# A change to a kernel

A Trainium2 kernel in Tile for eight cores. Each change is traced through the code before it is run; then its result is given, and at the end why.

## The inputs

From the reference program:

~~~python
D_MODEL = 1024
BATCH = 1
SEQ = 512
DEPTH = 2
HEAD_DIM = 64
N_SB_HEADS = 12
SB_WIDTH = N_SB_HEADS * HEAD_DIM
N_MEM_HEADS = 4
MEM_WIDTH = N_MEM_HEADS * HEAD_DIM
MEM_TOKENS = 256
MIX_WIDTH = SB_WIDTH + MEM_WIDTH
POOL_WINDOWS = (2, 4, 8, 16)
N_POOL_GROUPS = len(POOL_WINDOWS)
POOL_WIDTH = SB_WIDTH
POOL_GROUP = POOL_WIDTH // N_POOL_GROUPS
D_FF = -(-8 * D_MODEL // (3 * 256)) * 256
SB_BLOCK = 128
N_A_LAYERS = DEPTH // 2
N_B_LAYERS = DEPTH - N_A_LAYERS
EPS = 1e-6
kernel_name = "yoco_pool_stickbreak_hybrid"
_drawn_inputs = setup_float32
def setup_float32(seed: int = 0) -> dict:
    key = jax.random.key(0)
    ks = jax.random.split(key, 24)
    f32 = jnp.float32
    out_gain = (2.0 * DEPTH) ** -0.5
    def w(k, shape, fan_in, gain=1.0):
        return jax.random.normal(k, shape, f32) * (gain * fan_in ** -0.5)
    def g(k, shape):
        return 1.0 + 0.05 * jax.random.normal(k, shape, f32)
    na, nb = N_A_LAYERS, N_B_LAYERS
    return {
        "x": jax.random.normal(ks[0], (BATCH, SEQ, D_MODEL), f32),
        "mem": jax.random.normal(ks[1], (BATCH, MEM_TOKENS, D_MODEL), f32),
        "mem_norm": g(ks[2], (D_MODEL,)),
        "a_norm_mix": g(ks[3], (na, D_MODEL)),
        "a_w_in": w(ks[4], (na, D_MODEL, MIX_WIDTH), D_MODEL),
        "a_w_group": w(ks[5], (na, N_POOL_GROUPS, POOL_GROUP, POOL_GROUP), POOL_GROUP),
        "a_scale": g(ks[6], (na, POOL_WIDTH)),
        "a_w_mem_kv": w(ks[7], (na, D_MODEL, 2 * MEM_WIDTH), D_MODEL),
        "a_w_out": w(ks[8], (na, MIX_WIDTH, D_MODEL), MIX_WIDTH, out_gain),
        "a_norm_ffn": g(ks[9], (na, D_MODEL)),
        "a_w_gu": w(ks[10], (na, D_MODEL, 2 * D_FF), D_MODEL),
        "a_w_down": w(ks[11], (na, D_FF, D_MODEL), D_FF, out_gain),
        "kv_norm": g(ks[12], (D_MODEL,)),
        "w_kv": w(ks[13], (D_MODEL, 2 * SB_WIDTH), D_MODEL),
        "b_norm_mix": g(ks[14], (nb, D_MODEL)),
        "b_w_q": w(ks[15], (nb, D_MODEL, MIX_WIDTH), D_MODEL),
        "b_w_mem_kv": w(ks[16], (nb, D_MODEL, 2 * MEM_WIDTH), D_MODEL),
        "b_w_out": w(ks[17], (nb, MIX_WIDTH, D_MODEL), MIX_WIDTH, out_gain),
        "b_norm_ffn": g(ks[18], (nb, D_MODEL)),
        "b_w_gu": w(ks[19], (nb, D_MODEL, 2 * D_FF), D_MODEL),
        "b_w_down": w(ks[20], (nb, D_FF, D_MODEL), D_FF, out_gain),
        "final_norm": g(ks[21], (D_MODEL,)),
    }
def setup_float32(seed=0):
    import zlib
    import numpy as np
    out = dict(_drawn_inputs(seed))
    spreads = {}
    factors = {'mem_norm': 8.0,
     'a_norm_mix': 3.14,
     'a_scale': 2.838,
     'a_norm_ffn': 2.81,
     'kv_norm': 4.167,
     'b_norm_mix': 8.0,
     'b_norm_ffn': 3.206}
    for name, (base, spread) in spreads.items():
        noise = np.random.default_rng([zlib.crc32(name.encode()), seed]).standard_normal(out[name].shape)
        drawn = base * np.exp(spread * noise) if base else spread * noise
        out[name] = __import__('jax').numpy.asarray(drawn.astype(out[name].dtype))
    for name, factor in factors.items():
        out[name] = (out[name] * factor).astype(out[name].dtype)
    return out
def setup_inputs():
    return {k: jnp.asarray(v).astype(jnp.bfloat16) for k, v in setup_float32(0).items()}
~~~

## The kernel

This version passes the check below.

~~~python
import numpy as np
import ml_dtypes
from concourse import mybir
import concourse.bass as bass
BF = mybir.dt.bfloat16
F32 = mybir.dt.float32
HF = mybir.dt.float16
ALU = mybir.AluOpType
ACT = mybir.ActivationFunctionType
AXL = mybir.AxisListType
ALL = [list(range(8))]
AX = ("core_a", "core_b", "hbm")
EPS = 1e-6
NEG = -30000.0
FT = (128, 128, 96)
def input_shard_spec():
    return {"a_w_down": (None, AX, None), "b_w_down": (None, AX, None)}
def _tables():
    bf = ml_dtypes.bfloat16
    common = np.zeros((128, 512), np.float32)
    i = np.arange(128)
    common[:, 0:128] = np.eye(128)
    common[:, 128:256] = -(i[:, None] > i[None, :]).astype(np.float32)
    common[:, 256:384] = -1.0
    common[:, 384:512] = 1.0
    band = np.zeros((8, 128, 400), np.float32)
    mask = np.zeros((8, 128, 16), np.float32)
    for c in range(8):
        g, half = c // 2, c % 2
        w = 2 ** (g + 1)
        t = np.arange(256)
        pos = t + 256 * half
        cnt = np.minimum(pos + 1, w)
        full = np.zeros((272, 256), np.float32)
        for tt in range(256):
            for d in range(w):
                src = tt - d
                if pos[tt] - d >= 0:
                    full[src + 16, tt] += 1.0 / cnt[tt]
            full[tt + 16, tt] -= 1.0
        band[c, :, 0:256] = full[16:144]
        band[c, :, 256:384] = full[144:272, 128:256]
        band[c, 0:16, 384:400] = full[0:16, 0:16]
        q = 16 * c + np.arange(16)
        mask[c] = np.where(i[:, None] < q[None, :], 0.0, NEG)
    return common.astype(bf), band.astype(bf), mask.astype(bf)
def kernel(tc, ins, outs):
    nc = tc.nc
    common_np, band_np, mask_np = _tables()
    common_d = nc.inline_tensor(common_np, name="tbl_common")
    band_d = nc.inline_tensor(band_np, name="tbl_band")
    mask_d = nc.inline_tensor(mask_np, name="tbl_mask")
    V, S, PE, G = nc.vector, nc.scalar, nc.tensor, nc.gpsimd
    def after(dma, inst):
        if inst is not None:
            tc.add_manual_dep(
                dma.ins,
                inst.ins.name,
                mybir.DependencyInfo(mybir.DependencyClass.Sync, mybir.DependencyReason.DATA),
                reason="hold a load back",
            )
    with (
        tc.sbuf_pool(name="wts", bufs=1) as wp,
        tc.sbuf_pool(name="act", bufs=1) as ap,
        tc.sbuf_pool(name="tmp", bufs=2) as tp,
        tc.psum_pool(name="pb", bufs=6) as pb,
        tc.psum_pool(name="psm", bufs=2) as psm,
    ):
        S.preload_act_table_set("natural_log_exp_and_others")
        pid = nc.sync.partition_id()
        grp = pid // 2
        half = pid % 2
        ld = nc.sync.dma_start
        com = wp.tile([128, 512], BF, name="com")
        ident, tri = com[:, 0:128], com[:, 128:256]
        nones, ones = com[:, 256:384], com[:, 384:512]
        vt = wp.tile([64, 128], BF, name="vt")
        V.memset(vt[:], 0.0)
        vecs = ["a_norm_ffn", "kv_norm", "b_norm_mix", "b_norm_ffn", "final_norm"]
        fgb = wp.tile([128, 16], BF, name="fgb")
        x = ins["x"][0]
        front = wp.tile([128, 8192], BF, name="front", tag="wq")
        xt = [front[:, 1024 * t : 1024 * t + 1024] for t in range(2)]
        mt = [front[:, 2048 + 1024 * t : 3072 + 1024 * t] for t in range(2)]
        wkvm = front[:, 4096:6144].rearrange("p (k a n) -> p k a n", k=8, a=4)
        halo = front[0:16, 6144:7168]
        xe = front[0:64, 7168:8192]
        front2 = wp.tile([128, 8192], BF, name="front2", tag="wo")
        win = front2[:, 0:2560].rearrange("p (k n) -> p k n", k=8)
        woa = front2[:, 2560:4608].rearrange("p (t n) -> p t n", t=2)
        wg = wp.tile([96, 2, 192], BF, name="wg")
        band = wp.tile([128, 400], BF, name="band")
        mask = wp.tile([128, 16], BF, name="mask")
        gu = {}
        wd = {}
        pk = lambda w: w.rearrange("(p k) n -> p k n", k=8)
        kp = lambda w: w.rearrange("(k p) n -> p k n", p=128)
        row = lambda nm: ins[nm] if len(ins[nm].shape) == 1 else ins[nm][0]
        ld2 = nc.scalar.dma_start
        ld2(out=com[:], in_=common_d[:, :])
        for t in range(2):
            ld(out=xt[t], in_=x[bass.ds(half * 256 + 128 * t, 128), :])
        ld(out=halo, in_=x[bass.ds(half * 240, 16), :])
        for n, nm in enumerate(("mem_norm", "a_norm_mix")):
            ld2(out=fgb[:, 8 * n : 8 * n + 8], in_=row(nm).rearrange("(p k) -> p k", k=8))
        def load_mem_w(nm, o):
            src = pk(ins[f"{nm}_w_mem_kv"][0])
            for j in range(2):
                ld(out=wkvm[:, :, o + j, :], in_=src[:, :, bass.ds(grp * 64 + 256 * j, 64)])
        for t in range(2):
            off = half * 128 if t == 0 else 128 - half * 128
            ld(out=mt[t], in_=ins["mem"][0, bass.ds(off, 128), :])
        ld(out=win[:, :, 0:64], in_=pk(ins["a_w_in"][0])[:, :, bass.ds(grp * 64 + 768, 64)])
        ld(out=win[:, :, 64:320], in_=pk(ins["a_w_in"][0])[:, :, bass.ds(grp * 192, 256)])
        load_mem_w("a", 0)
        ld(out=band[:], in_=band_d[bass.ds(pid, 1), :, :].rearrange("o p n -> (o p) n"))
        ld(out=wg[:], in_=ins["a_w_group"][0, bass.ds(grp, 1), :, :].rearrange("o (t p) n -> p (o t) n", p=96))
        ld(out=vt[40:41, :], in_=ins["a_scale"][:, bass.ds(grp * 192, 128)])
        ld(out=vt[41:42, 0:64], in_=ins["a_scale"][:, bass.ds(grp * 192 + 128, 64)])
        for n, nm in enumerate(vecs):
            ld(out=vt[8 * n : 8 * n + 8, :], in_=row(nm).rearrange("(k p) -> k p", p=128))
        wo_src = ins["a_w_out"][0]
        ld(out=woa[:, 0, :], in_=wo_src[bass.ds(grp * 192, 128), :])
        ld(out=woa[0:64, 1, :], in_=wo_src[bass.ds(grp * 192 + 128, 64), :])
        ld(out=woa[64:128, 1, :], in_=wo_src[bass.ds(grp * 64 + 768, 64), :])
        for kb in range(4):
            ld(out=xe[16 * kb : 16 * kb + 16, :], in_=x[bass.ds(pid * 16 + 128 * kb, 16), :])
        def load_up(nm, dep=None, dep2=None):
            gu[nm] = wp.tile([128, 8, 2, 352], BF, name=f"gu{nm}")
            src = ins[f"{nm}_w_gu"][0].rearrange("(k p) (t n) -> p k t n", p=128, t=2)
            for k in range(8):
                after(ld(out=gu[nm][:, k], in_=src[:, k, :, bass.ds(pid * 352, 352)]), dep if k < 4 else dep2)
        def load_down(nm, dep):
            wd[nm] = wp.tile([128, 3, 1024], BF, name=f"wd{nm}")
            ds = ins[f"{nm}_w_down"][0]
            after(ld(out=wd[nm][:, 0:2, :], in_=ds[0:256, :].rearrange("(j p) n -> p j n", p=128)), dep)
            after(ld(out=wd[nm][0:96, 2, :], in_=ds[256:352, :]), dep)
        load_mem_w("b", 2)
        load_up("a")
        ld(out=mask[:], in_=mask_d[bass.ds(pid, 1), :, :].rearrange("o p n -> (o p) n"))
        id16 = wp.tile([128, 128], HF, name="id16")
        G.tensor_copy(id16[:], ident)
        eps = wp.tile([128, 1], F32, name="eps")
        V.memset(eps[:], EPS)
        fg = wp.tile([128, 16], F32, name="fg")
        V.tensor_copy(fg[:], fgb[:])
        bc = lambda a, shape: a.unsqueeze(len(a.shape)).to_broadcast(shape)
        stat = ap.tile([128, 5], F32, name="stat")
        rst = ap.tile([128, 5], F32, name="rst")
        xT = ap.tile([128, 8, 256], HF, name="xT", tag="drecv0")
        mT = ap.tile([128, 8, 256], HF, name="mT", tag="drecv1")
        hT = ap.tile([128, 8, 16], HF, name="hT")
        def rms_rows(src, rows, col):
            junk = tp.tile([128, 1024], BF, name="junk", bufs=1)
            S.activation(junk[0:rows], src, ACT.Square, accum_out=stat[0:rows, col : col + 1])
            S.activation(rst[0:rows, col : col + 1], stat[0:rows, col : col + 1], ACT.Ln, bias=eps[0:rows], scale=1.0 / 1024)
            S.activation(rst[0:rows, col : col + 1], rst[0:rows, col : col + 1], ACT.Exp, scale=-0.5)
        def flip(src, rows):
            ps = pb.tile([128, 8, rows], BF, name="big")
            sv = src.rearrange("p (j k) -> p k j", k=8)
            for k in range(8):
                PE.transpose(ps[:, k, :], sv[:, k, :], ident[0:rows, 0:rows])
            return ps
        eng = mybir.EngineType
        region = tc.manual_schedule(engines={eng.PE, eng.Activation, eng.DVE})
        region.__enter__()
        def scaled(dst, ps, col, rows):
            V.tensor_tensor(dst, ps[:], bc(fg[:, col : col + 8], [128, 8, rows]), op=ALU.mult)
        zeros = front2[:, 4608:5120]
        V.memset(zeros, 0.0)
        def warm(n, cols=512):
            ps = pb.tile([128, 512], F32, name="big")
            for _ in range(n):
                PE.matmul(ps[:, 0:cols], zeros[:, 0:128], zeros[:, 0:cols], start=True, stop=True)
        warm(6)
        for t in range(2):
            ps = flip(xt[t], 128)
            scaled(xT[:, :, 128 * t : 128 * t + 128], ps, 8, 128)
            rms_rows(xt[t], 128, t)
        ps = flip(halo, 16)
        V.tensor_tensor(hT[:], ps[:], bc(fg[:, 8:16], [128, 8, 16]), op=ALU.mult)
        rms_rows(halo, 16, 4)
        for t in range(2):
            ps = flip(mt[t], 128)
            scaled(mT[:, :, 128 * t : 128 * t + 128], ps, 0, 128)
        rms_rows(mt[0], 128, 2)
        warm(3)
        def mem_kv(dst, o, pool, nm, t):
            ps = pool.tile([128, 128], F32, name=nm)
            for k in range(8):
                PE.matmul(
                    ps[:], mT[:, k, 128 * t : 128 * t + 128], wkvm[:, k, o : o + 2].rearrange("p a b -> p (a b)"),
                    start=k == 0, stop=k == 7,
                )
            S.activation(dst[:, t, :], ps[:], ACT.Copy, scale=rst[:, 2 + t : 3 + t])
        u = []
        kvs = ap.tile([128, 2, 128], HF, name="kvs")
        kTa = ap.tile([64, 256], HF, name="kTa")
        qT = ap.tile([64, 256], HF, name="qT")
        def project(src, rows, t, col, c0):
            ps = pb.tile([rows, 256], F32, name="big")
            for k in range(8):
                PE.matmul(ps[:, c0:256], src[:, k, :], win[:, k, c0:256], start=k == 0, stop=k == 7)
            ut = ap.tile([rows, 256], HF, name=f"u{t}")
            S.activation(ut[:, c0:256], ps[:, c0:256], ACT.Copy, scale=rst[0:rows, col : col + 1])
            u.append(ut)
        project(xT[:, :, 0:128], 128, 0, 0, 0)
        project(xT[:, :, 128:256], 128, 1, 1, 0)
        project(hT[:], 16, 2, 4, 64)
        rms_rows(mt[1], 128, 3)
        for t in range(2):
            mem_kv(kvs, 0, pb, "big", t)
            ps = psm.tile([64, 128], HF, name="sm")
            PE.transpose(ps[:], u[t][:, 0:64], id16[:])
            V.tensor_copy(qT[:, 128 * t : 128 * t + 128], ps[:])
        ps = psm.tile([64, 256], HF, name="sm")
        for t in range(2):
            PE.transpose(ps[:, 128 * t : 128 * t + 128], kvs[:, t, 0:64], id16[:])
        V.tensor_copy(kTa[:], ps[:])
        vps = psm.tile([128, 64], BF, name="sm")
        PE.transpose(vps[:], vt[:], ident[0:64, 0:64])
        gains = wp.tile([128, 64], F32, name="gains")
        V.tensor_copy(gains[:], vps[:])
        gain = {n: gains[:, 8 * j : 8 * j + 8] for j, n in enumerate(vecs)}
        slab = ap.tile([128, 2, 256], HF, name="slab")
        prT = ap.tile([128, 2, 256], HF, name="prT")
        sview = lambda a: a.rearrange("p (s b i) -> p s b i", b=2, s=8)
        pview = lambda a: a.rearrange("p (b s i) -> p s b i", b=2, s=8)
        class Softmax:
            def __init__(self, ps, scale):
                self.ps, self.scale = ps, scale
                self.mx = tp.tile([128, 1], F32, name="mx")
                self.nb = tp.tile([128, 1], F32, name="nb")
                V.tensor_reduce(self.mx[:], ps, axis=AXL.X, op=ALU.max)
                V.tensor_scalar(self.nb[:], self.mx[:], -scale, None, op0=ALU.mult)
            def exp(self):
                self.sm = tp.tile([128, 1], F32, name="smx")
                self.e = tp.tile([128, 256], F32, name="esm")
                S.activation(self.e[:], self.ps, ACT.Exp, bias=self.nb[:], scale=self.scale, accum_out=self.sm[:])
            def div(self):
                rs = tp.tile([128, 1], F32, name="rsx")
                pn = tp.tile([128, 256], HF, name="pn")
                V.reciprocal(rs[:], self.sm[:])
                V.tensor_scalar(pn[:], self.e[:], rs[:], None, op0=ALU.mult)
                return pn
        soft = []
        for t in range(2):
            ps = pb.tile([128, 256], F32, name="big")
            PE.matmul(ps[:], qT[:, 128 * t : 128 * t + 128], kTa[:], start=True, stop=True)
            soft.append(Softmax(ps[:], 0.125))
            soft[t].exp()
        pT = ap.tile([96, 2, 256], HF, name="pooledT")
        for c in range(2):
            sl = slice(64 + 96 * c, 160 + 96 * c)
            ps = pb.tile([96, 256], F32, name="big")
            PE.matmul(ps[:], u[0][:, sl], band[:, 0:256], start=True, stop=False)
            PE.matmul(ps[:, 128:256], u[1][:, sl], band[:, 256:384], start=False, stop=False)
            PE.matmul(ps[:, 0:16], u[2][:, sl], band[0:16, 384:400], start=False, stop=True)
            S.activation(pT[:, c, :], ps[:], ACT.Copy)
        pns = [soft[t].div() for t in range(2)]
        warm(2)
        for t in range(2):
            pt = psm.tile([128, 2, 128], HF, name="sm")
            for j in range(2):
                PE.transpose(pt[:, j, :], pns[t][:, 128 * j : 128 * j + 128], id16[:])
            V.tensor_copy(prT[:, :, 128 * t : 128 * t + 128], pt[:])
        for t, (d0, dn) in enumerate(((0, 128), (128, 64))):
            ps = pb.tile([dn, 256], F32, name="big")
            for c in range(2):
                PE.matmul(ps[:], wg[:, c, d0 : d0 + dn], pT[:, c, :], start=c == 0, stop=c == 1)
            S.activation(sview(slab[0:dn, t]), pview(ps[:]), ACT.Copy, scale=gains[0:dn, 40 + t : 41 + t])
        warm(2, 256)
        ps_mem = psm.tile([128, 256], F32, name="sm")
        for j in range(2):
            PE.matmul(ps_mem[64:128, :], kvs[:, j, 64:128], prT[:, j, :], start=j == 0, stop=j == 1)
        V.tensor_copy(sview(slab[64:128, 1]), pview(ps_mem[64:128, :]))
        xsend = ap.tile([128, 8, 8, 32], HF, name="xsend", tag="dsend0")
        pss = [pb.tile([128, 2, 256], F32, name="big") for _ in range(4)]
        for t in range(2):
            for m in range(8):
                PE.matmul(
                    pss[m // 2][:, m % 2, :], woa[:, t, 128 * m : 128 * m + 128], slab[:, t, :],
                    start=t == 0 and m % 2 == 0, stop=t == 1, skip_group_check=True,
                )
        def evac_send(dst, ps, m):
            o = dst[:, :, m : m + 2, :].rearrange("p s m t -> p m s t")
            i = ps.rearrange("p m (s t) -> p m s t", s=8)
            if m % 4 == 0:
                S.activation(o, i, ACT.Copy)
            else:
                V.tensor_copy(o, i)
        for m in range(0, 8, 2):
            evac_send(xsend, pss[m // 2], m)
        warm(12, 384)
        xrecv = ap.tile([128, 8, 256], HF, name="xrecv")
        with tc.collective(replica_groups=ALL, shared_outs=[xrecv[:]], sems=1, stream="M") as cc:
            inc = cc.remote_dma_broadcast_einops(
                xrecv[:], xsend.rearrange("p s m t -> p s (m t)"), remote_sem=cc.sems[0], rearrange="R p S f -> S p R f"
            )
            cc.wait_inc(cc.sems[0], inc, acquire=[xrecv[:]])
        def split(xn, nm):
            hi = ap.tile([128, 256], BF, name=f"hi{nm}", tag=f"hi{nm[-1]}")
            lo = ap.tile([128, 256], HF, name=f"lo{nm}", tag=f"lo{nm[-1]}")
            xf = xn.rearrange("p a b -> p (a b)")
            V.tensor_copy(hi[:], xf)
            V.tensor_tensor(lo[:], xf, hi[:], op=ALU.subtract)
            return hi, lo
        class Norm:
            def __init__(self, s, ps_x, gs, nm, dt=HF, keep=True):
                self.s, self.ps, self.gs, self.nm, self.dt = s, ps_x, gs, nm, dt
                self.sq = tp.tile([128, 8, 32], BF, name="sq")
                S.activation(self.sq[:], ps_x[:], ACT.Square)
                self.xg = []
                for j, g in enumerate(gs):
                    xg = tp.tile([128, 8, 32], F32, name=f"xg{j}{s}", bufs=1)
                    V.tensor_tensor(xg[:], ps_x[:], bc(gain[g], [128, 8, 32]), op=ALU.mult)
                    self.xg.append(xg)
                if keep:
                    self.xn = tp.tile([128, 8, 32], F32, name=f"xn{s}", bufs=1)
                    V.tensor_copy(self.xn[:], ps_x[:])
            def rstd(self):
                ps = psm.tile([128, 32], F32, name="sm")
                for k in range(8):
                    PE.matmul(ps[:], ones, self.sq[:, k, :], start=k == 0, stop=k == 7)
                self.r = tp.tile([128, 32], F32, name=f"r{self.s}")
                S.activation(self.r[:], ps[:], ACT.Ln, bias=eps[:], scale=1.0 / 1024)
                S.activation(self.r[:], self.r[:], ACT.Exp, scale=-0.5)
            def out(self):
                res = []
                for j, xg in enumerate(self.xg):
                    h = tp.tile([128, 8, 32], self.dt, name=f"h{self.s}{j}{self.nm}", tag=f"h{self.s}{j}")
                    V.tensor_tensor(h[:], xg[:], self.r.unsqueeze(1).to_broadcast([128, 8, 32]), op=ALU.mult)
                    res.append(h)
                return res
            def parts(self):
                return split(self.xn, f"{self.nm}{self.s}")
        def proj(ps_out, w, kslice, rhs_of_k, first):
            for k in range(8):
                mm = PE.matmul(ps_out, w[:, k, kslice], rhs_of_k(k), start=first and k == 0, stop=k == 7, skip_group_check=True)
            return mm
        def gather_h(s, h, nm):
            dst = ap.tile([128, 8, 256], HF, name=f"hall{nm}{s}", tag=f"hall{s}")
            with tc.collective(replica_groups=ALL, shared_outs=[dst[:]], sems=1, stream=s) as cc:
                inc = cc.remote_dma_broadcast_einops(
                    dst[:], h.rearrange("p k t -> p (k t)"), remote_sem=cc.sems[0], repeat="R p f -> S p R f"
                )
                cc.wait_inc(cc.sems[0], inc, acquire=[dst[:]])
            return dst
        def ffn_up(s, nm):
            actT = acts[s] = ap.tile([128, 3, 256], HF, name=f"actT{nm}{s}", tag=f"actT{s}")
            hv = hall[s].rearrange("p r (k t) -> p r k t", k=8)
            last = None
            for j, sz in enumerate(FT):
                ps = pb.tile([128, 2, 256], F32, name="big")
                for t in range(2):
                    for k in range(8):
                        mm = PE.matmul(
                            ps[0:sz, t, :], gu[nm][:, k, t, 128 * j : 128 * j + sz], hv[:, :, k, :],
                            start=k == 0 and t == 0, stop=k == 7, skip_group_check=True,
                        )
                        marks.setdefault(f"gu{nm}{s}", mm)
                    if t == 0:
                        yield
                marks[f"gu{nm}{s}{j}"] = mm
                e = tp.tile([128, 256], F32, name=f"e{s}")
                V.tensor_scalar(e[0:sz], ps[0:sz, 0, :], -40.0, None, op0=ALU.max)
                if last:
                    V.tensor_tensor(*last, op=ALU.mult)
                for f, kw in ((ACT.Exp, {"scale": -1.0}), (ACT.Ln, {"bias": 1.0}), (ACT.Exp, {"scale": -1.0})):
                    S.activation(e[0:sz], e[0:sz], f, **kw)
                g = tp.tile([128, 256], F32, name=f"g{s}")
                V.tensor_copy(g[0:sz], ps[0:sz, 0, :])
                V.tensor_tensor(g[0:sz], g[0:sz], ps[0:sz, 1, :], op=ALU.mult)
                last = (actT[0:sz, j, :], e[0:sz], g[0:sz])
                yield
            V.tensor_tensor(*last, op=ALU.mult)
            yield
        def ffn_down(s, nm):
            actT = acts[s]
            dsend = ap.tile([128, 8, 8, 32], HF, name=f"dsend{nm}{s}", tag=f"dsend{s}")
            pss = []
            def mm(m, j):
                sz = FT[j]
                PE.matmul(
                    pss[m // 2][:, m % 2, :], wd[nm][0:sz, j, 128 * m : 128 * m + 128], actT[0:sz, j, :],
                    start=j == 0 and m % 2 == 0, stop=j == 2, skip_group_check=True,
                )
            for m in range(8):
                if m % 2 == 0:
                    pss.append(pb.tile([128, 2, 256], F32, name="big"))
                for j in range(2):
                    mm(m, j)
                if m == 3:
                    yield
            yield
            for m in range(0, 8, 2):
                mm(m, 2)
                mm(m + 1, 2)
                evac_send(dsend, pss[m // 2], m)
            drecv[s] = ap.tile([128, 8, 256], HF, name=f"drecv{nm}{s}", tag=f"drecv{s}")
            with tc.collective(replica_groups=ALL, shared_outs=[drecv[s][:]], sems=1, stream=s) as cc:
                inc = cc.remote_dma_broadcast_einops(
                    drecv[s][:], dsend.rearrange("p s m t -> p s (m t)"), remote_sem=cc.sems[0], rearrange="R p S f -> S p R f"
                )
                cc.wait_inc(cc.sems[0], inc, acquire=[drecv[s][:]])
            yield
        def flat(t):
            return t.rearrange("p a b -> p (a b)")
        def fold(s, parts, res):
            ps = psm.tile([128, 8, 32], F32, name="sm")
            terms = [res[0][:], res[1][:]] + parts
            for n, t in enumerate(terms):
                mm = PE.matmul(flat(ps), id16[:] if t.dtype == HF else ident, t, start=n == 0, stop=n == len(terms) - 1)
            return ps, mm
        marks, xres, hall, drecv, acts = {}, {}, {}, {}, {}
        def stage_a(s):
            ps = psm.tile([128, 8, 32], F32, name="sm")
            for n in range(4):
                PE.matmul(flat(ps), id16[:], xrecv[:, 2 * n + s, :], start=n == 0, stop=False, skip_group_check=True)
            own = slice(32 * s, 32 * s + 32)
            for k in range(8):
                mm = PE.matmul(
                    ps[:, k, :], xe[own, 128 * k : 128 * k + 128], ident[own, own], start=False, stop=k == 7, skip_group_check=True
                )
            marks[f"x1{s}"] = mm
            yield
            n = Norm(s, ps, ["a_norm_ffn"], "A")
            n.rstd()
            yield
            (h,) = n.out()
            hall[s] = gather_h(s, h, "A")
            xres[s] = n.parts()
            yield
        wkv = wp.tile([128, 8, 1536], BF, name="wkv")
        wq = wp.tile([128, 8, 1024], BF, name="wq", tag="wq")
        wob = wp.tile([128, 8, 1024], BF, name="wob", tag="wo")
        qbd, qmb = [], []
        for s in range(2):
            t_ = ap.tile([128, 6, 2, 2, 16], HF, name=f"qbd{s}")
            V.memset(t_[:], 0.0)
            qbd.append(t_)
            t_ = ap.tile([128, 2, 2, 32], HF, name=f"qmb{s}")
            V.memset(t_[:], 0.0)
            qmb.append(t_)
        kall, vall, oBs = {}, {}, {}
        def stage_c(s):
            ps, marks[f"x2{s}"] = fold(s, [drecv[s][:, r, :] for r in range(8)], xres[s])
            n = Norm(s, ps, ["kv_norm", "b_norm_mix"], "B")
            yield
            n.rstd()
            yield
            hk, hq = n.out()
            yield
            ps = psm.tile([128, 6, 32], F32, name="sm")
            for m in range(6):
                proj(ps[:, m, :], wkv, slice(128 * m, 128 * m + 128), lambda k: hk[:, k, :], True)
            ks = ap.tile([128, 16, 2, 6], HF, name=f"ks{s}")
            S.activation(ks.rearrange("p i b m -> p m b i"), ps.rearrange("p m (b i) -> p m b i", b=2), ACT.Copy)
            kall[s] = ap.tile([128, 8, 192], HF, name=f"kall{s}")
            with tc.collective(replica_groups=ALL, shared_outs=[kall[s][:]], sems=1, stream=s) as cc:
                inc = cc.remote_dma_broadcast_einops(
                    kall[s][:], ks.rearrange("p i b m -> p (i b m)"), remote_sem=cc.sems[0], repeat="R p f -> S p R f"
                )
                cc.wait_inc(cc.sems[0], inc, acquire=[kall[s][:]])
            yield
            ps = psm.tile([128, 6, 32], F32, name="sm")
            for m in range(6):
                marks[f"v{s}"] = proj(ps[:, m, :], wkv, slice(768 + 128 * m, 896 + 128 * m), lambda k: hk[:, k, :], True)
            vT = tp.tile([128, 6, 32], HF, name=f"vT{s}")
            S.activation(vT[:], ps[:], ACT.Copy)
            yield
            ps = psm.tile([128, 8, 32], F32, name="sm")
            for m in range(8):
                marks[f"q{s}"] = proj(ps[:, m, :], wq, slice(128 * m, 128 * m + 128), lambda k: hq[:, k, :], True)
                if m == 2:
                    pv = psm.tile([32, 768], HF, name="sm")
                    for m2 in range(6):
                        PE.transpose(pv[:, 128 * m2 : 128 * m2 + 128], vT[:, m2, :], id16[:])
                    vs = ap.tile([32, 768], HF, name=f"vs{s}")
                    V.tensor_copy(vs[:], pv[:])
                    for b in range(2):
                        vall[2 * s + b] = ap.tile([128, 768], HF, name=f"vall{2 * s + b}")
                    with tc.collective(replica_groups=ALL, shared_outs=[vall[2 * s][:], vall[2 * s + 1][:]], sems=1, stream=s) as cc:
                        inc = 0
                        for b in range(2):
                            inc += cc.remote_dma_broadcast_einops(
                                vall[2 * s + b][:], vs[16 * b : 16 * b + 16, :], remote_sem=cc.sems[0], repeat="R p f -> S (R p) f"
                            )
                        cc.wait_inc(cc.sems[0], inc, acquire=[vall[2 * s][:], vall[2 * s + 1][:]])
                    yield
            for h in range(2):
                pp = slice(64 * h, 64 * h + 64)
                V.tensor_scalar(
                    qbd[s][pp, :, :, h, :], ps[pp, 0:6, :].rearrange("p m (b i) -> p m b i", b=2), 0.125, None, op0=ALU.mult
                )
                V.tensor_copy(qmb[s][pp, :, h, :], ps[pp, 6:8, :])
            xres[s] = n.parts()
            yield
        def stage_m(s):
            oBs[s] = oB = ap.tile([128, 8, 32], HF, name=f"oB{s}")
            ps = psm.tile([128, 256], F32, name="sm")
            for pr in range(2):
                PE.matmul(
                    ps[64 * pr : 64 * pr + 64, :], qmb[s][:, pr].rearrange("p a b -> p (a b)"), kTB[:, pr, :], start=True, stop=True
                )
            sf = Softmax(ps[:], 0.125)
            sf.exp()
            yield
            pn = sf.div()
            yield
            pt = psm.tile([128, 2, 128], HF, name="sm")
            for j in range(2):
                PE.transpose(pt[:, j, :], pn[:, 128 * j : 128 * j + 128], id16[:])
            pmT = tp.tile([128, 2, 128], HF, name=f"pmT{s}")
            V.tensor_copy(pmT[:], pt[:])
            yield
            ps = psm.tile([128, 2, 64], F32, name="sm")
            for pr in range(2):
                for j in range(2):
                    PE.matmul(
                        ps[:, pr, :], vB[:, j, 2 * pr : 2 * pr + 2, :].rearrange("p a b -> p (a b)"), pmT[:, j, 64 * pr : 64 * pr + 64],
                        start=j == 0, stop=j == 1,
                    )
            for h in range(2):
                pp = slice(64 * h, 64 * h + 64)
                V.tensor_copy(oB[pp, 6:8, :], ps[pp, :, 32 * h : 32 * h + 32])
            yield
        f2 = lambda a: a.rearrange("p a b c -> p (a b c)")
        def stage_d(s):
            nkb = 2 * s + 2
            zs, sps, spbs, ws = {}, {}, {}, {}
            order = list(range(nkb)) if s == 0 else [0, 1, 2, 3]
            for kb in order:
                b0 = 1 if kb == nkb - 1 else 0
                nb = 2 - b0
                z = pb.tile([128, 6, nb, 32], F32, name="big")
                kv4 = kall[kb // 2].rearrange("p r (i b m) -> p (r i) b m", m=6, b=2)
                for pr in range(6):
                    mm = PE.matmul(
                        z[:, pr].rearrange("p a b -> p (a b)"),
                        kv4[:, :, kb % 2, pr],
                        qbd[s][:, pr, b0:2].rearrange("p a b c -> p (a b c)"),
                        start=pr == 0, stop=True, skip_group_check=True,
                    )
                marks[f"z{s}{kb}"] = mm
                if kb >= 2 * s:
                    PE.matmul(
                        z[:, :, 0, :], ident, mexp.rearrange("p a b c -> p a (b c)"), start=False, stop=True, skip_group_check=True
                    )
                zs[kb] = z
                sp = tp.tile([128, 6, nb, 32], F32, name=f"sp{kb}", bufs=1)
                V.tensor_scalar(sp[:], z[:], 40.0, None, op0=ALU.min)
                S.activation(sp[:], sp[:], ACT.Exp)
                S.activation(sp[:], sp[:], ACT.Ln, bias=1.0)
                sps[kb] = sp
                yield
            for kb in order:
                sp = sps[kb]
                spb = tp.tile(list(zs[kb].shape), BF, name=f"spb{kb}", bufs=1)
                V.tensor_tensor(sp[:], sp[:], zs[kb][:], op=ALU.max)
                G.tensor_copy(spb[:], sp[:])
                spbs[kb] = spb
                yield
            for kb in reversed(order):
                z = zs[kb]
                PE.matmul(f2(z[:]), tri, f2(spbs[kb][:]), start=False, stop=True, skip_group_check=True)
                for k2 in range(kb + 1, nkb):
                    if k2 == nkb - 1:
                        PE.matmul(z[:, :, 1, :], nones, spbs[k2][:, :, 0, :], start=False, stop=True, skip_group_check=True)
                    else:
                        PE.matmul(f2(z[:]), nones, f2(spbs[k2][:]), start=False, stop=True, skip_group_check=True)
                V.tensor_tensor(sps[kb][:], z[:], sps[kb][:], op=ALU.subtract)
                w = tp.tile(list(z.shape), BF, name=f"w{kb}", bufs=1)
                S.activation(w[:], sps[kb][:], ACT.Exp)
                ws[kb] = w
                yield
            ops = psm.tile([128, 6, 2, 32], F32, name="sm")
            first = True
            for kb in reversed(order):
                b0 = 1 if kb == nkb - 1 else 0
                for pr in range(6):
                    mm = PE.matmul(
                        ops[:, pr, b0:2, :].rearrange("p a b -> p (a b)"),
                        vall[kb][:, 128 * pr : 128 * pr + 128],
                        ws[kb][:, pr].rearrange("p a b -> p (a b)"),
                        start=first, stop=kb == 0, skip_group_check=True,
                    )
                    first = False
            marks[f"pv{s}"] = mm
            oB = oBs[s]
            for h in range(2):
                pp = slice(64 * h, 64 * h + 64)
                o, i = oB[pp, 0:6, :].rearrange("p m (b i) -> p m b i", b=2), ops[pp, :, :, 16 * h : 16 * h + 16]
                V.tensor_copy(o, i)
            yield
        def stage_e(s):
            ps = psm.tile([128, 8, 32], F32, name="sm")
            for n, t in enumerate(xres[s]):
                PE.matmul(flat(ps), id16[:] if t.dtype == HF else ident, t[:], start=n == 0, stop=False, skip_group_check=True)
            for m in range(8):
                proj(ps[:, m, :], wob, slice(128 * m, 128 * m + 128), lambda k: oBs[s][:, k, :], False)
            n = Norm(s, ps, ["b_norm_ffn"], "C")
            yield
            n.rstd()
            yield
            (h,) = n.out()
            hall[s] = gather_h(s, h, "B")
            xres[s] = n.parts()
            yield
        def stage_g(s):
            ps, _ = fold(s, [drecv[s][:, r, :] for r in range(8)], xres[s])
            n = Norm(s, ps, ["final_norm"], "D", BF, False)
            yield
            n.rstd()
            (y,) = n.out()
            yield
            ps = psm.tile([32, 1024], BF, name="sm")
            for k in range(8):
                PE.transpose(ps[:, 128 * k : 128 * k + 128], y[:, k, :], ident)
            yo = ap.tile([32, 1024], BF, name=f"yo{s}")
            V.tensor_copy(yo[:], ps[:])
            ya = ap.tile([128, 2, 1024], BF, name=f"ya{s}", tag=f"hall{s}")
            with tc.collective(replica_groups=ALL, shared_outs=[ya[:]], sems=1, stream=s) as cc:
                inc = 0
                for b in range(2):
                    inc += cc.remote_dma_broadcast_einops(
                        ya[:, b, :], yo[16 * b : 16 * b + 16, :], remote_sem=cc.sems[0], repeat="R p f -> S (R p) f"
                    )
                cc.wait_inc(cc.sems[0], inc, acquire=[ya[:]])
            for b in range(2):
                kb = 2 * s + b
                ld(out=outs[0][0, 128 * kb : 128 * kb + 128, :], in_=ya[:, b, :])
            yield
        def chain(*gens):
            for g in gens:
                yield from g()
        runs = {}
        def go(seq):
            for nm in seq.split():
                if nm not in runs:
                    kind, st = nm[:-1], int(nm[-1])
                    make = {
                        "a": stage_a, "c": stage_c, "m": stage_m, "d": stage_d, "e": stage_e, "g": stage_g,
                        "upa": lambda s: ffn_up(s, "a"), "upb": lambda s: ffn_up(s, "b"),
                        "dna": lambda s: ffn_down(s, "a"), "dnb": lambda s: ffn_down(s, "b"),
                    }
                    runs[nm] = make[kind](st)
                next(runs[nm])
        go("a0")
        load_down("a", marks["x10"])
        go("a1")
        go("a0")
        warm(2, 256)
        go("a0 a1")
        mkvb = ap.tile([128, 1, 128], HF, name="mkvb")
        mem_kv(mkvb, 2, pb, "big", 0)
        warm(2, 256)
        go("a1")
        mkv_all = ap.tile([128, 8, 128], HF, name="mkv_all")
        with tc.collective(replica_groups=ALL, shared_outs=[mkv_all[:]], sems=1, stream="M") as cc:
            inc = cc.remote_dma_broadcast_einops(
                mkv_all[:], mkvb.rearrange("p a b -> p (a b)"), remote_sem=cc.sems[0], repeat="R p f -> S p R f"
            )
            cc.wait_inc(cc.sems[0], inc, acquire=[mkv_all[:]])
        go("upa0 upa0")
        for k in range(0, 8, 2):
            after(ld(out=wkv[:, k : k + 2, :], in_=kp(ins["w_kv"])[:, k : k + 2, :]), marks["gua0"])
        go("upa0 upa0 upa0 upa0 upa1 upa0 dna0 dna0 dna0 upa1")
        kTB = ap.tile([128, 2, 256], HF, name="kTB")
        kks = []
        mv = mkv_all.rearrange("p (g h) c -> p g h c", h=2)
        for pr in range(2):
            kk = tp.tile([128, 2, 2, 64], HF, name="kk")
            V.tensor_copy(kk.rearrange("p t g c -> p g t c"), mv[:, 2 * pr : 2 * pr + 2, :, 0:64])
            kks.append(kk)
        vB = ap.tile([128, 2, 4, 64], HF, name="vB")
        for t in range(2):
            V.tensor_copy(vB[:, t], mv[:, :, t, 64:128])
        mexp = ap.tile([128, 6, 2, 16], BF, name="mexp")
        V.tensor_copy(mexp.rearrange("p a b c -> p (a b) c"), mask.unsqueeze(1).to_broadcast([128, 12, 16]))
        go("upa1 upa1")
        def load_rows(dst, src, k, n, mark):
            after(ld(out=dst[:, k : k + n, :], in_=kp(src)[:, k : k + n, :]), marks[mark])
        ps = psm.tile([128, 2, 256], HF, name="sm")
        for pr in range(2):
            for t in range(2):
                PE.transpose(ps[:, pr, 128 * t : 128 * t + 128], kks[pr][:, t].rearrange("p g c -> p (g c)"), id16[:])
        V.tensor_copy(kTB[:], ps[:])
        load_rows(wq, ins["b_w_q"][0], 0, 4, "gua11")
        go("c0")
        load_rows(wq, ins["b_w_q"][0], 4, 4, "x20")
        go("upa1 c0 c0 upa1 c0 upa1 c0 c0 c0 d0 d0 dna1 dna1 d0 d0 dna1 m0 d0 d0 m0")
        for k, mark in ((0, "v0"), (2, "q0"), (4, "z00"), (6, "z01")):
            load_rows(wob, ins["b_w_out"][0], k, 2, mark)
        go("m0 m0 d0 e0 c1 e0 c1 e0 c1 c1 c1 c1")
        load_up("b", marks["pv0"], marks["x21"])
        load_down("b", marks["v1"])
        go("c1 d1 d1 m1 d1 d1 m1 upb0 upb0 m1 d1 d1 m1 upb0 d1 d1 upb0 d1 d1 d1 d1 upb0 d1 e1 upb0 e1 upb0 e1")
        go("dnb0 dnb0 dnb0 upb1 upb1 upb1 upb1 upb1 g0 upb1 g0 dnb1 dnb1 upb1 g0 dnb1 g1 g1 g1")
        region.__exit__(None, None, None)
~~~

## The check

Each version is built for the chip and then run in the instruction-level simulator with its race detector on. The run must end, and the outputs must be finite and agree with the reference within bounds. A version can fail by a data race, a semaphore race, a deadlock, NaN or inf, wrong values, a read of memory that it has not written, or a refusal by the build. The simulator fills memory that was never written with NaN and refuses most reads of bytes that still belong to an earlier tile. Tile gives a tile its slot at its first write; tiles of one tag take their slots in the order in which the code first writes them, while other ready work may be reordered; a deadlock over slots is found when the kernel is built.

## Change 1, to the kernel above

~~~diff
--- before.py
+++ after.py
@@ -137,6 +137,10 @@
             after(ld(out=wd[nm][0:96, 2, :], in_=ds[256:352, :]), dep)
         load_mem_w("b", 2)
         load_up("a")
+        wkv = wp.tile([128, 8, 1536], BF, name="wkv")
+        def load_rows(dst, src, k, n, dep=None):
+            after(ld(out=dst[:, k : k + n, :], in_=kp(src)[:, k : k + n, :]), dep)
+        load_rows(wkv, ins["w_kv"], 0, 2)
         ld(out=mask[:], in_=mask_d[bass.ds(pid, 1), :, :].rearrange("o p n -> (o p) n"))
         id16 = wp.tile([128, 128], HF, name="id16")
         G.tensor_copy(id16[:], ident)
@@ -249,6 +253,7 @@
             PE.matmul(ps[:], qT[:, 128 * t : 128 * t + 128], kTa[:], start=True, stop=True)
             soft.append(Softmax(ps[:], 0.125))
             soft[t].exp()
+        warm(3)
         pT = ap.tile([96, 2, 256], HF, name="pooledT")
         for c in range(2):
             sl = slice(64 + 96 * c, 160 + 96 * c)
@@ -258,7 +263,7 @@
             PE.matmul(ps[:, 0:16], u[2][:, sl], band[0:16, 384:400], start=False, stop=True)
             S.activation(pT[:, c, :], ps[:], ACT.Copy)
         pns = [soft[t].div() for t in range(2)]
-        warm(2)
+        warm(3)
         for t in range(2):
             pt = psm.tile([128, 2, 128], HF, name="sm")
             for j in range(2):
@@ -269,7 +274,7 @@
             for c in range(2):
                 PE.matmul(ps[:], wg[:, c, d0 : d0 + dn], pT[:, c, :], start=c == 0, stop=c == 1)
             S.activation(sview(slab[0:dn, t]), pview(ps[:]), ACT.Copy, scale=gains[0:dn, 40 + t : 41 + t])
-        warm(2, 256)
+        warm(3)
         ps_mem = psm.tile([128, 256], F32, name="sm")
         for j in range(2):
             PE.matmul(ps_mem[64:128, :], kvs[:, j, 64:128], prT[:, j, :], start=j == 0, stop=j == 1)
@@ -291,7 +296,7 @@
                 V.tensor_copy(o, i)
         for m in range(0, 8, 2):
             evac_send(xsend, pss[m // 2], m)
-        warm(12, 384)
+        warm(14)
         xrecv = ap.tile([128, 8, 256], HF, name="xrecv")
         with tc.collective(replica_groups=ALL, shared_outs=[xrecv[:]], sems=1, stream="M") as cc:
             inc = cc.remote_dma_broadcast_einops(
@@ -431,7 +436,6 @@
             hall[s] = gather_h(s, h, "A")
             xres[s] = n.parts()
             yield
-        wkv = wp.tile([128, 8, 1536], BF, name="wkv")
         wq = wp.tile([128, 8, 1024], BF, name="wq", tag="wq")
         wob = wp.tile([128, 8, 1024], BF, name="wob", tag="wo")
         qbd, qmb = [], []
@@ -445,6 +449,7 @@
         kall, vall, oBs = {}, {}, {}
         def stage_c(s):
             ps, marks[f"x2{s}"] = fold(s, [drecv[s][:, r, :] for r in range(8)], xres[s])
+            yield
             n = Norm(s, ps, ["kv_norm", "b_norm_mix"], "B")
             yield
             n.rstd()
@@ -614,11 +619,16 @@
             n.rstd()
             (y,) = n.out()
             yield
-            ps = psm.tile([32, 1024], BF, name="sm")
-            for k in range(8):
-                PE.transpose(ps[:, 128 * k : 128 * k + 128], y[:, k, :], ident)
             yo = ap.tile([32, 1024], BF, name=f"yo{s}")
-            V.tensor_copy(yo[:], ps[:])
+            for h in range(2):
+                ps = psm.tile([32, 512], BF, name="sm")
+                for k in range(4):
+                    PE.transpose(ps[:, 128 * k : 128 * k + 128], y[:, 4 * h + k, :], ident)
+                o = yo[:, 512 * h : 512 * h + 512]
+                if h:
+                    S.activation(o, ps[:], ACT.Copy)
+                else:
+                    V.tensor_copy(o, ps[:])
             ya = ap.tile([128, 2, 1024], BF, name=f"ya{s}", tag=f"hall{s}")
             with tc.collective(replica_groups=ALL, shared_outs=[ya[:]], sems=1, stream=s) as cc:
                 inc = 0
@@ -637,6 +647,9 @@
         runs = {}
         def go(seq):
             for nm in seq.split():
+                if nm[0] == "w":
+                    warm(int(nm[1:]))
+                    continue
                 if nm not in runs:
                     kind, st = nm[:-1], int(nm[-1])
                     make = {
@@ -647,14 +660,15 @@
                     runs[nm] = make[kind](st)
                 next(runs[nm])
         go("a0")
-        load_down("a", marks["x10"])
+        load_rows(wkv, ins["w_kv"], 2, 2, marks["x10"])
         go("a1")
         go("a0")
         warm(2, 256)
         go("a0 a1")
         mkvb = ap.tile([128, 1, 128], HF, name="mkvb")
         mem_kv(mkvb, 2, pb, "big", 0)
-        warm(2, 256)
+        warm(3)
+        warm(3)
         go("a1")
         mkv_all = ap.tile([128, 8, 128], HF, name="mkv_all")
         with tc.collective(replica_groups=ALL, shared_outs=[mkv_all[:]], sems=1, stream="M") as cc:
@@ -663,8 +677,10 @@
             )
             cc.wait_inc(cc.sems[0], inc, acquire=[mkv_all[:]])
         go("upa0 upa0")
-        for k in range(0, 8, 2):
-            after(ld(out=wkv[:, k : k + 2, :], in_=kp(ins["w_kv"])[:, k : k + 2, :]), marks["gua0"])
+        load_down("a", marks["gua0"])
+        load_rows(wkv, ins["w_kv"], 4, 2, marks["gua0"])
+        load_rows(wkv, ins["w_kv"], 6, 2, marks["gua0"])
+        load_rows(wq, ins["b_w_q"][0], 0, 2, marks["gua0"])
         go("upa0 upa0 upa0 upa0 upa1 upa0 dna0 dna0 dna0 upa1")
         kTB = ap.tile([128, 2, 256], HF, name="kTB")
         kks = []
@@ -679,22 +695,21 @@
         mexp = ap.tile([128, 6, 2, 16], BF, name="mexp")
         V.tensor_copy(mexp.rearrange("p a b c -> p (a b) c"), mask.unsqueeze(1).to_broadcast([128, 12, 16]))
         go("upa1 upa1")
-        def load_rows(dst, src, k, n, mark):
-            after(ld(out=dst[:, k : k + n, :], in_=kp(src)[:, k : k + n, :]), marks[mark])
         ps = psm.tile([128, 2, 256], HF, name="sm")
         for pr in range(2):
             for t in range(2):
                 PE.transpose(ps[:, pr, 128 * t : 128 * t + 128], kks[pr][:, t].rearrange("p g c -> p (g c)"), id16[:])
         V.tensor_copy(kTB[:], ps[:])
-        load_rows(wq, ins["b_w_q"][0], 0, 4, "gua11")
+        load_rows(wq, ins["b_w_q"][0], 2, 2, marks["gua11"])
         go("c0")
-        load_rows(wq, ins["b_w_q"][0], 4, 4, "x20")
-        go("upa1 c0 c0 upa1 c0 upa1 c0 c0 c0 d0 d0 dna1 dna1 d0 d0 dna1 m0 d0 d0 m0")
+        load_rows(wq, ins["b_w_q"][0], 4, 2, marks["x20"])
+        load_rows(wq, ins["b_w_q"][0], 6, 2, marks["x20"])
+        go("c0 upa1 c0 c0 upa1 c0 upa1 c0 c0 c0 d0 d0 dna1 dna1 d0 d0 dna1 m0 d0 w2 d0 m0")
         for k, mark in ((0, "v0"), (2, "q0"), (4, "z00"), (6, "z01")):
-            load_rows(wob, ins["b_w_out"][0], k, 2, mark)
-        go("m0 m0 d0 e0 c1 e0 c1 e0 c1 c1 c1 c1")
+            load_rows(wob, ins["b_w_out"][0], k, 2, marks[mark])
+        go("m0 w2 m0 d0 e0 c1 e0 c1 e0 c1 c1 c1 c1 c1")
         load_up("b", marks["pv0"], marks["x21"])
         load_down("b", marks["v1"])
         go("c1 d1 d1 m1 d1 d1 m1 upb0 upb0 m1 d1 d1 m1 upb0 d1 d1 upb0 d1 d1 d1 d1 upb0 d1 e1 upb0 e1 upb0 e1")
-        go("dnb0 dnb0 dnb0 upb1 upb1 upb1 upb1 upb1 g0 upb1 g0 dnb1 dnb1 upb1 g0 dnb1 g1 g1 g1")
+        go("dnb0 dnb0 dnb0 upb1 upb1 upb1 upb1 upb1 upb1 dnb1 dnb1 upb1 dnb1 g0 g0 g0 w3 g1 g1 g1")
         region.__exit__(None, None, None)
~~~

### Trace

1. Hunks in order.
 - `wkv` is created earlier (own tag, same size), `load_rows` moves up with a `dep` argument, and rows 0-1 of `wkv` load without a hold.
 - `warm(3)` is added after the softmax exps; three other warms become `warm(3)`, `warm(3)` and `warm(14)`. Each takes a `big` PSUM slot and reads `zeros`.
 - The later `wkv` creation is removed.
 - `stage_c` gains a `yield` between `fold` and `Norm`.
 - `stage_g` splits the output transpose into two `[32, 512]` `sm` tiles, evacuated by V and then S.
 - `go` accepts `w<n>`, which calls `warm(n)`.
 - `load_down("a")` moves behind `gua0`; `wkv` rows are re-spread; the first `wq` rows load after `gua0`.
 - `mem_kv` is followed by two `warm(3)`.
 - The schedule strings change: `w2` before the `wob` loads, `w2` after them, `w3` near the end, and extra `c0`/`c1` steps.

2. `wkv` moved. Is anything shared with it? Its default tag is its own name, and `wp` has one slot per tag, so it occupies the same bytes as before. `kp` is defined above it, and `after` returns at once on `None`. The four loads cover k = 0-1, 2-3, 4-5 and 6-7. `marks["x10"]` is set in the first `go("a0")` and `marks["gua0"]` in `go("upa0 upa0")`, both before use. The only reader, `stage_c`, is traced after all four.

3. `wq` loads moved up. `wq` shares tag `wq`, one slot, with `front`. Who still reads `front` after the new first write? Its readers are the `flip`s and `rms_rows` on `xt`, `mt` and `halo`, `mem_kv` through `wkvm`, and `xe` in the first step of `stage_a`. The last of these is `mem_kv(mkvb, 2, ...)`, traced before `go("upa0 upa0")`. So every `front` access precedes the `wq` load in code order, and none of them needs `wq`. The rows are 0-1, 2-3, 4-5 and 6-7, all written before the q projection. Closed.

4. `load_down("a")` behind `gua0`: `wd["a"]` is read first by `dna0`, which comes later in the next `go`. The new wait is on the first up matmul, which does not need `wd`. Closed.

5. Extra yield in `stage_c`. There are now 8 yields: fold, Norm, rstd, out, K, V, inside q, end. Steps for c0: one in `go("c0")`, then 1+2+1+3 = 7, total 8. For c1: 1+1+5 = 7 in the `m0 w2 m0 ...` string plus one in the next, total 8. `marks["v0"]`, `["q0"]`, `["x21"]` and `["v1"]` all exist when asked for, since V is step 6 and `c1` has taken 7 by then. Does the held `fold` bank starve `sm` (2 slots)? For c1 one `e0` step lies between: the slots hold e0's `ps` and c1's fold; e0's step 2 `rstd` needs a slot, and e0's `ps` was last read in `Norm` in e0's step 1. That slot frees. No cycle there.

6. `stage_g`: each half is 512 BF elements = 1024 B per partition, inside one 2 KiB bank. The two halves use different `sm` slots. S and V may read PSUM and write SBUF. `yo` halves 0:512 and 512:1024 are both written before the collective reads `yo`. Schedule: `upb1` runs 6 steps, then `dnb1 dnb1`, then the 7th. The j=1 product is issued in step 6 of `ffn_up`, before `dnb1` uses j=0 and 1; the j=2 product is in step 7, before the third `dnb1`. Three `g0` and three `g1` steps match. Sound.

7. Now the warms. `def warm` executes `PE.matmul(ps[:, 0:cols], zeros[:, 0:128], zeros[:, 0:cols], ...)`, and `zeros = front2[:, 4608:5120]`. `front2` is allocated with `tag="wo"`, and `wob = wp.tile([128, 8, 1024], BF, name="wob", tag="wo")` shares that tag in `wp` with `bufs=1`. Both take 16384 B per partition in one slot. So which warms come after the first write of `wob`?
 - Added or enlarged warms in the front section, the two `warm(3)` after `mem_kv`, and `w2` in `... m0 d0 w2 d0 m0`: all before the `wob` loads.
 - `w2` in `go("m0 w2 m0 d0 e0 ...")`: after `load_rows(wob, ...)` in code, before `e0`.
 - `w3` in the last `go`: after everything of `e0` and `e1`.
 In the original the last warm was `warm(2, 256)` before the up projection, so no such use existed.

8. What does the late read do? `front2` is one tile; its release follows every accessor, and these now include the `w2` and `w3` matmuls. `wob` can take the slot only on that release, so its first load waits for the last `w3` matmul. Does `w2` alone hurt? It precedes `e0` on PE and needs only a `big` bank and `zeros`; the loads would merely be late.

9. Does `w3` close a cycle? `stage_e(0)` runs `proj(ps[:, m, :], wob, ...)` on PE, waiting for the `wob` loads. `tc.manual_schedule(engines={eng.PE, ...})` fixes PE order to code order, so `w3` stands behind `e0`, `e1`, `upb*`, `dnb*` and `g0`. Chain: `e0` matmul → `wob` load → release of `front2` → `w3` matmul → PE order behind `e0`. That is a loop.

10. Could reordering escape it? `warm` takes a `big` tile, and tiles of one tag are first written in code order. The `big` tiles of `upb0` precede that of `w3` and read `hall[0]`, which comes out of `e0`. Even without the fixed PE order the loop remains. Is there a line that separates `zeros` from `front2`, or moves `wob` to another tag? The diff contains none; `zeros` and both `tag="wo"` allocations are untouched.

11. Might it show as a stale read instead? That would need `wob` to overwrite `front2` while a traced reader is outstanding; the release rule waits for all accessors, so the slot is not handed over early. Slot deadlocks are found at build, ahead of any simulated read.

12. Ranking: the slot cycle over tag `wo` is certain on every schedule and is met when the kernel is built. The moved loads, the extra yield and the split transpose showed no fault. The forecast is a deadlock: `wob` waits for a tile that `w3` keeps alive, while `w3` waits behind the consumers of `wob`.

Verdict before the run: it deadlocks (chance of passing: 4 in 100).

### Result

The version deadlocked.

~~~text
concourse.bass_interp.DeadlockException: Deadlock detected!
Tile wob_446 (needed by I-1116, InstDMACopy from kernel.py::142) is waiting for a slot of tag 'wo' of pool 'wts' (bufs=1); all of that tag's slots are held by front2_117.
If the tiles on a line above must be live at the same time, raise bufs= for their tag or give some of them another tag.
Core 0, ins I-1153, InstMatmult from kernel.py::344 deadlocked waiting for instruction I-1116, InstDMACopy from kernel.py::142 to complete in instruction I-1153
Core 0, ins I-1154, InstMatmult from kernel.py::344 deadlocked waiting for instruction I-1116, InstDMACopy from kernel.py::142 to complete in instruction I-1154
Core 0, ins I-1154, InstMatmult from kernel.py::344 deadlocked waiting for instruction I-1153, InstMatmult from kernel.py::344 to start in instruction I-1154
Core 0, ins I-1155, InstMatmult from kernel.py::344 deadlocked waiting for instruction I-1154, InstMatmult from kernel.py::344 to start in instruction I-1155
Core 0, ins I-1158, InstMatmult from kernel.py::344 deadlocked waiting for instruction I-1118, InstDMACopy from /
~~~

## Trying a fix

Step 9 found it: front2_117 holds the single slot of tag 'wo' for w3's read of zeros; wob_446's load I-1116 waits for that slot, and matmuls I-1153 to I-1155 wait behind the load. A separate zeros tile frees front2 before w2 and w3.

~~~diff
--- before.py
+++ after.py
@@ -171,6 +171,6 @@
         def scaled(dst, ps, col, rows):
             V.tensor_tensor(dst, ps[:], bc(fg[:, col : col + 8], [128, 8, rows]), op=ALU.mult)
-        zeros = front2[:, 4608:5120]
-        V.memset(zeros, 0.0)
+        zeros = wp.tile([128, 512], BF, name="zeros")
+        V.memset(zeros[:], 0.0)
         def warm(n, cols=512):
             ps = pb.tile([128, 512], F32, name="big")
~~~

With zeros under its own tag, the last readers of front2 are the front matmuls on win and woa, all ahead of the wob loads, so the loop is gone. The new tile adds 1024 B per partition to roughly 204700 B, below the usable space of about 208 KiB. The PSUM slots, marks and step counts behind w2 and w3 recount cleanly. A fault hidden by the build stop, or numerical drift, remains the small risk. Chance of passing: 90 in 100.

The patched version passed the check.

The run confirms that the slot cycle is gone and that no second fault that this check can find stood behind it; the patched version was not run on a chip. The patch cures the fault: `zeros` keeps its contents under its own tag, and all warms of the change stay, `w2` and `w3` included. It gives up 1024 B per partition of `wts` and no overlap. No run tested `w2` without `w3`, or any other hunk alone.

## Why change 1 failed

The rule is Tile's own: with `bufs=1`, a tag's next tile gets the slot only after every accessor of the earlier tile, and a read through a slice such as `zeros` counts. The message confirms the wait. In the first passing kernel every `warm` precedes the `wob` loads in code order, the last being the `warm(2, 256)` after `mem_kv`, so `front2` could be released before `stage_e` needed `wob`.

On a chip. The build stops while the instructions are being ordered, so no program exists and nothing reaches a chip.

The trace in hindsight. Steps 7 to 9 decided it: the shared tag, the late `w3`, and PE order behind `e0`. They hold. The part of the message printed does not show a `w3` matmul; that link rests on the code.

The recounts hold: 8 yields in `stage_c` with c0 at 1+7 and c1 at 7+1, 7 in `ffn_up`, 3 each in `ffn_down` and `stage_g`, and 16384 B for each `wo` tile.

Step 8's remark that with `w2` alone "the loads would merely be late" was not run. Step 10's escape test was not needed for the cycle, since `tc.manual_schedule` already keeps PE in code order. The doubts closed in steps 2 to 6 are borne out by the patched version, which keeps those lines.

To carry over. When a helper that reads a slice of a tile gets new, later calls, find the tile behind the slice, its tag and `bufs`, and check that no new call falls after a successor of that tag whose consumers the call must follow.
